# A change to a kernel

A Trainium2 kernel in raw Bass. Each change is traced through the code before it is run; then its result is given, and at the end why.

## The inputs

From the reference program:

~~~python
D_MODEL = 1024
BATCH = 1
SEQ = 512
DEPTH = 1
DEC_BATCH = 8
DEC_SEQ = 4
PAST_LEN = 4096
PAGE_SIZE = 128
HEAD_DIM = 64
Q_BLOCK = 128
NSA_HEADS = 8
NSA_KV_GROUPS = 2
NSA_HPG = NSA_HEADS // NSA_KV_GROUPS
CMP_LEN = 32
CMP_STRIDE = 16
CMP_HIDDEN = 2 * HEAD_DIM
SLC_LEN = 64
SLC_TOPN = 16
SLC_Q_BLOCK = 64
NSA_WIN = 512
FORCE_BONUS = 1.0e4
RWKV_HEADS = 8
RWKV_W = RWKV_HEADS * HEAD_DIM
R_DECAY = 64
R_ICLR = 64
R_GATE = 128
SHIFT_W = 3 * RWKV_W + R_DECAY + R_ICLR + R_GATE
GN_EPS = 64e-5
DIL_CONFIGS = ((128, 1), (512, 4), (2048, 16))
DIL_HPG = 4
DIL_HEADS = DIL_HPG * len(DIL_CONFIGS)
DIL_W = DIL_HEADS * HEAD_DIM
FF_HIDDEN = -(-8 * D_MODEL // (3 * 256)) * 256
NSA_Q = NSA_HEADS * HEAD_DIM
NSA_KV = 2 * NSA_KV_GROUPS * HEAD_DIM
NSA_GATE = 3 * NSA_HEADS
IN_SPLITS = (NSA_Q, NSA_KV, NSA_KV, NSA_KV, NSA_GATE, SHIFT_W, DIL_W, DIL_W, DIL_W, 3 * D_MODEL)
IN_W = sum(IN_SPLITS)
DEEPNORM_ALPHA = (2 * DEPTH) ** 0.25
DEEPNORM_BETA = (8 * DEPTH) ** -0.25
~~~

The reference program's inputs, by name, type and shape:

~~~text
x_prompt: float32 [1, 512, 1024]
x_sample: float32 [8, 4, 1024]
cache_nsa_cmp: float32 [1, 320, 2, 2, 128, 64]
cache_nsa_slc: float32 [1, 320, 2, 2, 128, 64]
cache_nsa_win: float32 [1, 8, 2, 2, 512, 64]
state_rwkv: float32 [1, 8, 8, 64, 64]
state_rwkv_shift: float32 [1, 8, 1, 1792]
cache_dil0: float32 [1, 8, 2, 4, 128, 64]
cache_dil1: float32 [1, 8, 2, 4, 512, 64]
cache_dil2: float32 [1, 8, 2, 4, 2048, 64]
page_table: int32 [8, 32]
c_prompt: float32 [1, 1024]
c_sample: float32 [8, 1024]
w_ada: float32 [1, 1024, 6144]
b_ada: float32 [1, 6144]
w_in: float32 [1, 1024, 8472]
phi_w1: float32 [1, 2, 32, 64, 128]
phi_pe: float32 [1, 2, 32, 64]
phi_w2: float32 [1, 2, 128, 64]
rw_mu: float32 [1, 1792]
rw_w0: float32 [1, 512]
rw_w2: float32 [1, 64, 512]
rw_a0: float32 [1, 512]
rw_a2: float32 [1, 64, 512]
rw_g2: float32 [1, 128, 512]
rw_kk: float32 [1, 512]
rw_ka: float32 [1, 512]
rw_rk: float32 [1, 8, 64]
rw_gn_g: float32 [1, 512]
rw_gn_b: float32 [1, 512]
w_br_a: float32 [1, 512, 1024]
w_br_b: float32 [1, 512, 1024]
w_br_c: float32 [1, 256, 1024]
w_o: float32 [1, 1024, 1024]
ln1_g: float32 [1, 1024]
ln1_b: float32 [1, 1024]
ln2_g: float32 [1, 1024]
ln2_b: float32 [1, 1024]
w_ffn1: float32 [1, 1024, 5632]
w_ffn2: float32 [1, 2816, 1024]
~~~

## The kernel

This version passes the check below. Parts that the changes do not touch are left out, as marked.

~~~python
import math
from contextlib import ExitStack
import numpy as np
import concourse.bass as bass
from concourse import mybir
P = 128
D = 1024
KD = D // P
SEQ = 512
DB, DT = 8, 4
NS = DB * DT
NT = SEQ + NS
# ... lines 13 to 19 left out
SHIFT_W = 1792
# ... lines 21 to 25 left out
DIL = ((128, 1), (512, 4), (2048, 16))
# ... lines 27 to 32 left out
I32 = mybir.dt.int32
# ... lines 34 to 65 left out
class Chain:
    def __init__(self, eng, sem):
        self.eng, self.sem, self.n = eng, sem, 0
    def __call__(self, ins):
        ins.then_inc(self.sem, 1)
        self.n += 1
        self.eng.wait_ge(self.sem, self.n)
# ... lines 73 to 82 left out
def sb_maker(nc, ctx, phase):
    return lambda name, shape, dt=F32: ctx.enter_context(nc.sbuf_tensor(f"{phase}_{name}", shape, dt))
def ps_maker(nc, ctx, phase):
    return lambda name, shape: ctx.enter_context(nc.psum_tensor(f"{phase}_{name}", shape, F32))
def conditioning(nc, a, m):
    with ExitStack() as ctx:
        sem, sb, ps = (f(nc, ctx, "ada") for f in (sem_maker, sb_maker, ps_maker))
# ... lines 90 to 101 left out
        loaded, xloaded, ploaded = sem("loaded"), sem("xloaded"), sem("ploaded")
# ... lines 103 to 105 left out
        vch, modulated, high = sem("vch"), sem("modulated"), sem("high")
# ... lines 107 to 210 left out
def split_high(eng, hi, x):
    return eng.tensor_copy(hi, x)
def split_low(eng, lo, x, hi):
    return eng.tensor_tensor(lo, x, hi.bitcast(F32), ALU.subtract)
# ... lines 215 to 220 left out
def weave(*programs):
    heads = [[next(p), i, p] for i, p in enumerate(programs)]
    while heads:
        first = min(heads, key=lambda x: (x[0], x[1]))
        try:
            first[0] = next(first[2])
        except StopIteration:
            heads.remove(first)
# ... lines 229 to 232 left out
class Projection:
# ... lines 234 to 236 left out
    def __init__(self, nc, a, m, ctx):
        sem, sb, ps = (f(nc, ctx, "inp") for f in (sem_maker, sb_maker, ps_maker))
# ... lines 239 to 254 left out
        self.loaded = [sem(f"w{i}") for i in range(self.NW)]
        self.high, self.low, self.done, self.evac, self.turned, self.kept, self.sig = (
            sem(s) for s in ("high", "low", "done", "evac", "turned", "kept", "sig"))
# ... lines 258 to 261 left out
        self.ch = sem("ch")
# ... lines 263 to 268 left out
    def sync(self, sp):
        a = self.a
        w_r = a["w_in"][0].rearrange("(k p) n -> p k n", p=P)
        def load(n):
            c, t, rows = self.tiles[n]
            if n >= self.NW:
                sp.wait_ge(self.low, n - self.NW + 1)
            sp.dma_start(self.w[:, n % self.NW, :, 0:rows], w_r[:, :, c:c + rows]).then_inc(self.loaded[n % self.NW], 16)
        yield self.at(0) - 2
        for n in range(self.NW):
            load(n)
        for n, (c, t, rows) in enumerate(self.tiles):
            if n + self.NW < len(self.tiles):
                yield self.at(n, -3)
                load(n + self.NW)
            yield self.at(n, KD + 1)
            if n in self.stored_tiles:
                sp.wait_ge(self.evac, 2 * n + 2)
                sp.dma_start(a["PT"][t * P:t * P + rows, :], self.o[0:rows, n % 3, :]).then_inc(self.stored[n % 3], 16)
            if n - 1 in self.turns:
                yield self.at(n, KD + 4)
                self.emit(sp, n - 1)
    def emit(self, sp, n):
        a, t = self.a, self.tiles[n][1]
        if n in self.token:
            i, c = self.token.index(n), TM_TILES.index(t) * P
            sp.wait_ge(self.kept, self.turn_mark(n) + 2)
            sp.dma_start(a["TM"][0:SEQ, c:c + P].rearrange("(t p) c -> p t c", p=P), self.tok[:, i % 2, 0:4, :]).then_inc(self.tstored[i % 2], 16)
            sp.dma_start(a["TM"][SEQ:NT, c:c + P], self.tok[0:NS, i % 2, 4, :]).then_inc(self.tstored[i % 2], 16)
        elif n in self.gates:
            sp.wait_ge(self.sig, 2)
            sp.dma_start(a["GA"][SEQ:NT, :], self.gate[0:NS, 4, :]).then_inc(self.gstored, 16)
        else:
            f = self.shift.index(n)
            sp.wait_ge(self.kept, self.turn_mark(n) + 1)
# ... lines 304 to 313 left out
    def tensor(self, pe):
        ident, acc, o = self.m["ident"], self.acc, self.o
        def turn_prompt(n):
            rows = self.tiles[n][2]
            pe.wait_ge(self.evac, 2 * n + 2)
            if self.turn_mark(n):
                pe.wait_ge(self.kept, self.turn_mark(n))
# ... lines 321 to 323 left out
        def turn_sample(n):
            rows = self.tiles[n][2]
            pe.wait_ge(self.kept, self.turn_mark(n) + 1)
            pe.transpose(self.tb[0:NS, 0:rows], o[0:rows, n % 3, SEQ:NT], ident[0:rows, 0:rows]).then_inc(self.turned, 1)
        def turn_shift(n):
            pe.wait_ge(self.evac, 2 * n + 2)
            if self.turn_mark(n):
                pe.wait_ge(self.kept, self.turn_mark(n))
# ... lines 332 to 352 left out
    def scalar(self, act):
        nc, m = self.nc, self.m
        def cast(n):
            rows = self.tiles[n][2]
            act.wait_ge(self.loaded[n % self.NW], 16 * (n // self.NW + 1))
            if n >= 2:
                act.wait_ge(self.done, 2 * (n - 1))
            nc.scalar.activation(self.wh[:, n % 2, :, 0:rows], self.w[:, n % self.NW, :, 0:rows], ACT.Copy).then_inc(self.high, 1)
        def keep_prompt(n):
# ... lines 362 to 374 left out
            x.then_inc(self.kept, 1)
        def keep_sample(n):
            act.wait_ge(self.turned, self.turn_mark(n) + 2)
            if n in self.token:
                i = self.token.index(n)
                nc.scalar.activation(self.tok[0:NS, i % 2, 4, :], self.tb[0:NS, 0:P], ACT.Copy).then_inc(self.kept, 1)
            else:
                nc.scalar.activation(self.gate[0:NS, 4, :], self.tb[0:NS, 0:24], ACT.Sigmoid).then_inc(self.kept, 1)
                act.sem_inc(self.sig, 1)
                act.wait_ge(self.kept, self.turn_mark(n) + 2)
# ... lines 385 to 387 left out
        for n, (c, t, rows) in enumerate(self.tiles):
# ... lines 389 to 400 left out
            for h in range(2):
                act.wait_ge(self.done, 2 * n + 1 + h)
                nc.scalar.activation(self.o[0:rows, n % 3, h * HN:(h + 1) * HN], self.acc[0:rows, h, 0:HN], ACT.Copy).then_inc(self.evac, 1)
    def vector(self, dve):
        for n, (c, t, rows) in enumerate(self.tiles):
            yield self.at(n - 1, -0.4) if n else self.at(0) - 0.9
            dve.wait_ge(self.high, n + 1)
            split_low(dve, self.wl[:, n % 2, :, 0:rows], self.w[:, n % self.NW, :, 0:rows], self.wh[:, n % 2, :, 0:rows]).then_inc(self.low, 1)
# ... lines 409 to 440 left out
        src = a["cache_nsa_win" if name == "win" else f"cache_{name}"][0].rearrange("b v h t d -> (b v h) (t d)")
        dst = a[f"o_{name}_s"][0].rearrange("b v h t d -> (b v h) (t d)")
# ... lines 443 to 446 left out
def shift_caches(eng, proj, a, copied):
    pieces = cache_pieces(a)
    first, last = 15, len(proj.tiles) - 2
    for i, (dst, src) in enumerate(pieces):
        n = first + i * (last - first) // len(pieces)
        yield proj.at(n)
        eng.wait_ge(proj.done, 2 * n)
        eng.dma_start(dst, src).then_inc(copied, 16)
# ... lines 455 to 460 left out
CH = 64
NCH = SEQ // CH
HALF_LIFE = math.exp(-0.5)
NL = 6
ITER = 18
PROLOGUE = 17
# ... lines 467 to 472 stand in the diff
        self.nc, self.a, self.m, self.proj = nc, a, m, proj
        self.masks, self.reset = sb("masks", [P, 10, CH]), sb("reset", [P, 4 * P])
        self.w2, self.g2 = sb("w2", [P, 512]), sb("g2", [P, 512])
        self.omka, self.eps = sb("omka", [P, 4]), sb("eps", [P, 1])
# ... lines 477 to 502 left out
        self.consts, self.sht, self.ch, self.free = (sem(n) for n in ("consts", "sht", "ch", "free"))
        self.pbl, self.mixed, self.squashed, self.lora, self.lorad, self.squares, self.summed, self.rooted = (
            sem(n) for n in ("pbl", "mixed", "squashed", "lora", "lorad", "squares", "summed", "rooted"))
        self.bonused, self.bsum, self.cumd, self.exps, self.final, self.turned, self.tkept = (
            sem(n) for n in ("bonused", "bsum", "cumd", "exps", "final", "turned", "tkept"))
# ... lines 508 to 510 left out
        self.s0, self.x1, self.x1k, self.osp, self.ok, self.u, self.uk, self.sd, self.sk, self.od, self.oadd, self.cch = (
            sem(n) for n in ("s0", "x1", "x1k", "osp", "ok", "u", "uk", "sd", "sk", "od", "oadd", "cch"))
# ... lines 513 to 530 left out
    def sync(self, sp):
        a = self.a
        yield -16
        sp.dma_start(self.shs, a["state_rwkv_shift"][0].rearrange("b o w -> (b o) w")).then_inc(self.consts, 16)
        sp.dma_start(self.w2[0:64, :], a["rw_w2"][0]).then_inc(self.consts, 16)
        sp.dma_start(self.w2[64:128, :], a["rw_a2"][0]).then_inc(self.consts, 16)
        sp.dma_start(self.g2[:, :], a["rw_g2"][0]).then_inc(self.consts, 16)
        sp.dma_start(self.masks[:, :, :], a["c_masks"].rearrange("l p q -> p l q")).then_inc(self.consts, 16)
        sp.dma_start(self.reset[:, :], a["c_reset"]).then_inc(self.consts, 16)
        pt = a["PT"][TILE0["pb"] * P:TILE0["pb"] * P + SHIFT_W, :].rearrange("(n p) t -> p n t", p=P)
        for e in range(5):
            yield (-0.1, 5)[e] if e < 2 else self.e_at(e, -3)
            if e == 0:
                for s in range(3):
                    sp.wait_ge(self.proj.stored[s], 16 * len(range(s, 14, 3)))
                sp.dma_start(self.pbt[:, :, 1:NS + 1], pt[:, :, SEQ:NT]).then_inc(self.pbl, 16)
                continue
            sp.wait_ge(self.mixed, 2 * e)
            t = e - 1
            if t == 0:
                sp.dma_start(self.pbt[:, :, 1:P + 1], pt[:, :, 0:P]).then_inc(self.pbl, 16)
                yield 10
                sp.wait_ge(self.dqk, 6)
                for q in range(6):
                    sp.dma_start(a["DQ"][:, q, :], self.dq[q]).then_inc(self.dqs, 16)
            else:
                sp.dma_start(self.pbt[:, :, :], pt[:, :, t * P - 1:(t + 1) * P]).then_inc(self.pbl, 16)
        yield start_of(5) + 1
        sp.wait_ge(self.fink, 1)
        sp.dma_start(a["o_rwkv_p"][0, 0].rearrange("h i j -> i h j"), self.so).then_inc(self.m["prompt_state_out"], 16)
    def pool(self, pool):
        yield 0
        pool.memset(self.S[:, :, :], 0.0).then_inc(self.s0, 1)
        yield 10.5
        pool.wait_ge(self.dqs, 96)
        self.sample.load(pool)
        yield start_of(5)
        self.sample.store(pool)
# ... lines 569 to 657 left out
    def prepare_vector(self, dve):
# ... lines 659 to 667 left out
        for e in range(5):
# ... lines 669 to 738 left out
            if t >= 2:
                dve.wait_ge(self.od, 2 * (t - 1))
# ... lines 741 to 797 left out
    def chunk_scalar(self, act):
        for t in range(4):
            yield start_of(t) + 8.4
            act.wait_ge(self.akd, t + 1)
            self.nc.scalar.activation(self.akv[:, t % 2, :], self.B[:, 0], ACT.Copy).then_inc(self.akk, 1)
            for l in range(1, NL):
                yield start_of(t) + 9.4 + (l - 1) * 1.8
                act.wait_ge(self.lvx, t * (NL - 1) + l)
                self.nc.scalar.activation(self.X, self.blocks(self.B[:, 0]), ACT.Copy).then_inc(self.xk, 1)
# ... lines 807 to 848 left out
    def state_tensor(self, pe):
        pos, at, C, S = self.pos, self.at, self.C, self.S
        hc = lambda h: slice(h * HD, (h + 1) * HD)
        pc = lambda h: slice(pos(h) * HD, (pos(h) + 1) * HD)
        for c in range(NCH):
# ... lines 854 to 861 left out
            else:
                pe.wait_ge(self.sk, c)
                pe.wait_ge(self.oadd, c)
# ... lines 865 to 888 left out
            pe.wait_ge(self.ok, c + 1)
            for h in range(8):
# ... lines 891 to 893 left out
                i = pe.matmul(o, vt[cb, hc(h)], ark[cb, pos(h), :], start=False, stop=True)
            i.then_inc(self.od, 1)
        yield start_of(5)
        pe.wait_ge(self.sk, NCH)
# ... lines 898 to 901 left out
    def state_scalar(self, act):
        c = Chain(act, self.sach)
        nc, C = self.nc, self.C
        for n in range(NCH):
# ... lines 906 to 908 left out
            if n:
                act.wait_ge(self.od, n)
            nc.scalar.activation(self.U[cb, :], C[cb, 0], ACT.Copy, scale=-1.0).then_inc(self.uk, 1)
            act.wait_ge(self.osp, n + 1)
            nc.scalar.activation(self.m["obT"][:, :, n * CH:(n + 1) * CH], C[:, 1, 0:4 * CH].rearrange("p (f c) -> p f c", f=4),
                                 ACT.Copy).then_inc(self.ok, 1)
        yield start_of(5) + 0.4
        act.wait_ge(self.fin, 1)
        c(nc.scalar.activation(self.so, self.D[0:HD, :].rearrange("p (h j) -> p h j", h=8), ACT.Copy))
        act.sem_inc(self.free, 1)
        act.sem_inc(self.fink, 1)
    def state_vector(self, dve):
        C, S = self.C, self.S
        c_ = Chain(dve, self.cch)
        hp = lambda x: x.rearrange("p (a c) -> p a c", a=2)
        f4 = lambda x: x[:, 0:4 * CH].rearrange("p (f c) -> p f c", f=4)
        for c in range(NCH):
# ... lines 926 to 934 left out
            dve.tensor_tensor(S[:, :, :], S[:, :, :], self.gam[:, t % 2, :, c % 2:c % 2 + 1].to_broadcast([P, 4, HD]), ALU.mult).then_inc(self.sk, 1)
            yield self.c_at(c, 4.2)
            dve.wait_ge(self.od, c + 1)
            oc = self.m["obT"][:, :, c * CH:(c + 1) * CH]
            dve.tensor_tensor(oc, oc, f4(C[:, 1]), ALU.add).then_inc(self.oadd, 1)
# ... lines 940 to 945 stand in the diff
            w, cols = self.width(e), self.cols(e)
            o = m["obT"][:, :, cols]
            if e == 0:
                yield start_of(5) + 11
                pe.wait_ge(self.sample.back, 16)
# ... lines 951 to 955 left out
            if e:
                pe.wait_ge(self.oadd, 2 * e)
# ... lines 958 to 968 left out
    def norm_scalar(self, act):
        c = Chain(act, self.nach)
# ... lines 971 to 977 left out
    def norm_vector(self, dve):
        c = Chain(dve, self.nch)
# ... lines 980 to 1012 left out
class SampleRecurrence:
    HR = HD // 2
    HH = HR // 2
    def __init__(self, nc, a, m, ot, sem, sb):
# ... lines 1017 to 1024 left out
        self.loaded, self.ch, self.done, self.back = (sem(s) for s in ("sloaded", "sch", "sdone", "sback"))
    def load(self, sp):
        st, HR = self.a["state_rwkv"][0].rearrange("b h i j -> (b h) i j"), self.HR
        for ih in range(2):
            sp.dma_start(self.S[ih * 64:ih * 64 + 64], st[:, ih * HR:(ih + 1) * HR, :]).then_inc(self.loaded, 16)
            for b in range(DB):
                p0 = ih * 64 + b * 8
                rows = self.a["DQ"][b * DT:(b + 1) * DT]
                for t in range(DT):
                    sp.dma_start(self.q[t][p0:p0 + 8], rows[t, 0:5].rearrange("q (h d) -> h q d", h=8)).then_inc(self.loaded, 16)
                sp.dma_start(self.vs[p0:p0 + 8], rows[:, 5, :].rearrange("t (h d) -> h t d", h=8)[:, :, ih * HR:(ih + 1) * HR]).then_inc(self.loaded, 16)
    def vector(self, dve, start, pace):
        B = [P, self.HH, HD]
        over_i = lambda x: x.unsqueeze(1).to_broadcast(B)
        over_j = lambda x: x.unsqueeze(2).to_broadcast(B)
        c = Chain(dve, self.ch)
        for t in range(DT):
            r, d, k, kk, b = (self.q[t][:, j, :] for j in range(5))
            for i in range(2):
                at = start + pace * (2 * t + i)
                half = slice(i * self.HH, (i + 1) * self.HH)
                S, sa, v, o, tmp = self.S[:, half, :], self.sa[:, half], self.vs[:, t, half], self.o[:, t, half], self.tmp
                yield at
                if t == 0 and i == 0:
                    dve.wait_ge(self.loaded, 16 * (2 + 2 * DB * (DT + 1)))
                c(dve.tensor_tensor(tmp, S, over_i(kk), ALU.mult))
                yield at + 0.1 * pace
                c(dve.tensor_reduce(sa, tmp, AX, ALU.add))
                yield at + 0.2 * pace
                c(dve.tensor_tensor(S, S, over_i(d), ALU.mult))
                yield at + 0.3 * pace
                c(dve.tensor_tensor(tmp, over_j(sa), over_i(b), ALU.mult))
                yield at + 0.4 * pace
                c(dve.tensor_tensor(S, S, tmp, ALU.subtract))
                yield at + 0.5 * pace
                c(dve.tensor_tensor(tmp, over_j(v), over_i(k), ALU.mult))
                yield at + 0.6 * pace
                c(dve.tensor_tensor(S, S, tmp, ALU.add))
                yield at + 0.7 * pace
                c(dve.tensor_tensor(tmp, S, over_i(r), ALU.mult))
                yield at + 0.8 * pace
                c(dve.tensor_reduce(o, tmp, AX, ALU.add))
        dve.sem_inc(self.done, 1)
# ... lines 1068 to 1078 left out
def project_and_mix(nc, a, m):
    with ExitStack() as ctx:
        sem, sb = (f(nc, ctx, "rws") for f in (sem_maker, sb_maker))
        proj = Projection(nc, a, m, ctx)
        mix = Mixer(nc, a, m, ctx, proj)
        mix.sample = SampleRecurrence(nc, a, m, mix.ot, sem, sb)
# ... lines 1085 to 1091 stand in the diff
            def _(pe):
                weave(proj.tensor(pe), mix.prepare_tensor(pe), mix.chunk_tensor(pe), mix.state_tensor(pe), mix.norm_tensor(pe))
            @block.scalar
            def _(act):
                weave(proj.scalar(act), mix.prepare_scalar(act), mix.chunk_scalar(act), mix.state_scalar(act), mix.norm_scalar(act))
# ... lines 1097 to 1106 stand in the diff
    NX = 256 + SEQ // 16
    def __init__(self, nc, a, m, ctx):
        sem, sb, ps = (f(nc, ctx, "cmp") for f in (sem_maker, sb_maker, ps_maker))
        self.nc, self.a, self.m = nc, a, m
# ... lines 1111 to 1113 left out
        self.nwin = lambda s: self.NX - 1 if s == DB - 1 else NC_S
        self.mark, n = [], 0
        for s, c in self.work:
            self.mark.append(n)
            n += 2 * self.nhalf(s)
# ... lines 1119 to 1128 stand in the diff
        sb("pad", [P, 8])
        m["R"] = self.first = first = sb("R", [P, 4, 2, 1024])
        second = m["hT"][:, :, :].rearrange("p k t -> p (k t)")[:, 0:4096]
        self.w1 = second.rearrange("p (v c h) -> p v c h", v=2, c=16)
        second = second.rearrange("p (r h n) -> p r h n", r=2, h=2)
# ... lines 1134 to 1176 stand in the diff
                col = TM_COL["cmp"] + c * HD
                pool.dma_start(self.Rp[0:32, c % 2, :].rearrange("c (l d) -> c l d", l=16),
                               a["TM"][0:SEQ, col:col + HD].rearrange("(c l) d -> c l d", l=16)).then_inc(self.gotp[c % 2], 16)
        pool.wait_ge(self.turned, self.read(DB * 4 - 5))
        t = TILE0["qa"] * P
        qA, kvA = (self.first[:, i].rearrange("p h n -> p (h n)") for i in range(2))
        for g in range(GRP):
            pool.dma_start(qA[g * HD:(g + 1) * HD].rearrange("p (n t) -> p n t", n=HPG),
                           a["PT"][t + g * 256:t + (g + 1) * 256, 0:SEQ].rearrange("(n d) t -> d n t", d=HD)).then_inc(self.m["pat_q"], 16)
        for i, (name, col) in enumerate((("kvs", "slc"), ("kvw", "win"))):
            t = TILE0[name] * P
            pool.dma_start(kvA[:, i * SEQ:(i + 1) * SEQ], a["PT"][t:t + P, 0:SEQ]).then_inc(self.m["pat_in"], 16)
            c = TM_COL[col] + P
            pool.dma_start(kvA[:, 1024 + i * 512:1024 + (i + 1) * 512].rearrange("p (k c) -> p k c", k=4),
                           a["TM"][0:SEQ, c:c + P].rearrange("(k p) c -> p k c", p=P)).then_inc(self.m["pat_in"], 16)
        pool.wait_ge(self.turned, self.read(DB * 4 - 1))
        dist = self.first[:, 2:4].rearrange("p i h n -> p (i h n)")
        pool.dma_start(dist[:, 0:SEQ], a["c_dist"][0]).then_inc(self.m["pat_in"], 16)
        pool.dma_start(dist[:, 4 * SEQ:4 * SEQ + 128].rearrange("p (n k) -> p n k", n=4), a["c_distc"].rearrange("n p k -> p n k")).then_inc(self.m["pat_in"], 16)
    def arrived(self, w):
        return 32 * (w // self.NR + 1)
    def tensor(self, pe):
        m, pT, pH, pK, hid, w2 = self.m, self.pT, self.pH, self.pK, self.hid, self.w2
        def turn(w):
            s, c = self.work[w]
            pe.wait_ge(self.got[w % self.NR], self.arrived(w))
            k = self.mark[w]
            for h in range(self.nhalf(s)):
                r = self.rows(h)
                x = self.R(w)[:, h, :] if h < 2 else self.Rp[0:r, c % 2, :]
                if h == 2:
                    pe.wait_ge(self.gotp[c % 2], 16 * (c // 2 + 1))
                for kq in range(2):
                    if k >= 4:
                        pe.wait_ge(self.kept, k - 3)
# ... lines 1212 to 1214 left out
                    i.then_inc(self.turned, 1)
                    k += 1
        def hidden(w):
            s, c = self.work[w]
# ... lines 1219 to 1225 stand in the diff
                xh, xl = self.RTh[:, w % 2, q % 8, x], self.RTl[:, w % 2, q % 8, x]
                for n, (l, r) in enumerate(((hi, xh), (hi, xl), (lo, xh))):
                    i = pe.matmul(pH[:, w % 2, 0:nw], l, r, start=(q == 0 and n == 0), stop=(q == 15 and n == 2))
            i.then_inc(self.hd, 1)
        def project(w):
# ... lines 1231 to 1233 left out
            if w >= 2:
                pe.wait_ge(self.ok, w - 1)
            nw = self.nwin(s)
            if v == 0:
                i = pe.matmul(pK[g * HD:(g + 1) * HD, w % 2, 0:nw], w2[:, 0, :], hid[:, w % 2, 0:nw], start=True, stop=True)
            else:
                for h in range(self.nhalf(s)):
                    n = (P, NC_S - P, NC_P)[h]
                    i = pe.matmul(pK[0:n, w % 2, h * HD:(h + 1) * HD], hid[:, w % 2, h * P:h * P + n], w2[:, 1, :], start=True, stop=True)
            i.then_inc(self.od, 1)
        yield -1
        turn(0)
        yield -0.5
        pe.wait_ge(self.loaded, 32)
        pe.transpose(pK[:, 0, 256:288], self.per[:, :], m["ident"][0:32, 0:32]).then_inc(self.pet, 1)
        for w in range(len(self.work)):
# ... lines 1250 to 1273 stand in the diff
        yield len(self.work)
        project(len(self.work) - 1)
    def keep_at(self, w):
        s, c = self.work[w]
# ... lines 1278 to 1281 left out
    def scalar(self, act):
        nc = self.nc
        def high(w):
            if w >= 2:
                act.wait_ge(self.hd, w - 1)
            for k, at, x in self.keep_at(w):
                act.wait_ge(self.turned, k + 1)
                nc.scalar.activation(self.RTh[at], x, ACT.Copy).then_inc(self.high, 1)
        yield -0.9
        high(0)
        for w, (s, c) in enumerate(self.work):
            if w + 1 < len(self.work):
                yield w + 0.1
                high(w + 1)
            yield w + 0.85
# ... lines 1297 to 1304 stand in the diff
        act.wait_ge(self.m["pat_q"], 32)
        qA = self.first[:, 0].rearrange("p h n -> p (h n)").rearrange("p (n t) -> p n t", n=HPG)
        for h, slope in enumerate(slopes(GRP * HPG)):
# ... lines 1308 to 1331 stand in the diff
        def result(w):
            s, c = self.work[w]
            v, g = c // 2, c % 2
            pK = self.pK
            dve.wait_ge(self.od, w + 1)
            nw = self.nwin(s)
            if v == 0:
                gp = slice(g * HD, (g + 1) * HD)
                if s == DB - 1:
                    dve.tensor_copy(m["kcT"][gp, DB, 0:NC_P], pK[gp, w % 2, 256:256 + NC_P])
                dve.tensor_copy(m["kcT"][gp, s, 0:NC_S], pK[gp, w % 2, 0:NC_S]).then_inc(self.ok, 1)
            else:
                for h in range(self.nhalf(s)):
                    n = (P, NC_S - P, NC_P)[h]
                    dst = m["vc"][0:n, s, h, g * HD:(g + 1) * HD] if h < 2 else m["vc"][0:n, DB, 0, g * HD:(g + 1) * HD]
                    i = dve.tensor_copy(dst, pK[0:n, w % 2, h * HD:(h + 1) * HD])
                i.then_inc(self.ok, 1)
        yield -2.9
        weights(0)
        yield -0.8
        for x in self.keep_at(0):
# ... lines 1353 to 1359 stand in the diff
                    yield w + 0.12 + 0.1 * j
# ... lines 1361 to 1372 stand in the diff
        yield len(self.work) + 0.5
        result(len(self.work) - 1)
class Dilated:
    PIECE = 2048
    NB = 3
    NEW = 32
    def __init__(self, nc, a, m, ctx, cmp):
        sem, sb = (f(nc, ctx, "sdi") for f in (sem_maker, sb_maker))
# ... lines 1381 to 1393 left out
        self.oo = cmp.dbias[:, :, :].rearrange("p g n -> p (g n)")[:, 0:DT * HD].rearrange("p (t d) -> p t d", t=DT)
        self.tmp = m["ocT"][:, :, :].rearrange("p k t -> p (k t)")[:, 0:1024]
        (self.fl, self.qtr, self.qk, self.qd, self.loaded, self.sx, self.ex, self.ch, self.fin, self.ft, self.used, self.jch, self.qsp, self.zeroed,
         self.low, self.turned, self.least, self.top, self.wx, self.parts, self.whole) = (
            sem(n) for n in ("fl", "qtr", "qk", "qd", "loaded", "sx", "ex", "ch", "fin", "ft", "used", "jch", "qsp", "zeroed",
# ... lines 1399 to 1404 left out
    def load(self, eng, i):
        g, v, p = self.order[i]
        cache, done, buf = self.a[f"cache_dil{g}"][0], self.here[i % self.NB], self.kv[:, i % self.NB]
        for h in range(4):
            for s in range(4):
# ... lines 1410 to 1417 left out
                eng.dma_start(dst, src).then_inc(done, 16)
    def sync(self, sp):
        a, m = self.a, self.m
        t = TILE0["qc"] * P
        sp.dma_start(self.qf, a["PT"][t:t + 768, SEQ:NT].rearrange("(n p) t -> p n t", p=P)).then_inc(self.fl, 16)
        sp.dma_start(self.bias[:, :, :, :], a["c_dbias"]).then_inc(self.loaded, 16)
        self.load(sp, 0)
        self.load(sp, 1)
        sp.wait_ge(self.zeroed, 1)
        for g in range(3):
            for v in range(2):
                c = TM_COL["kc" if v == 0 else "vc"] + 256 * g
                for h in range(4):
                    sp.dma_start(self.new[NS * h:NS * (h + 1):4, g, v], a["TM"][SEQ:NT, c + h * HD:c + (h + 1) * HD].rearrange("(b i) d -> b i d", i=DT)
                                 ).then_inc(self.loaded, 16)
        for i in range(2, len(self.order)):
            if i == 2:
                sp.wait_ge(self.qd, 1)
            if i >= self.NB:
                sp.wait_ge(self.used, i - self.NB + 1)
            self.load(sp, i)
# ... lines 1439 to 1445 left out
    def tensor(self, pe):
# ... lines 1447 to 1462 left out
        pe.wait_ge(cmp.ok, u)
# ... lines 1464 to 1466 left out
        pe.wait_ge(cmp.ok, u + 1)
# ... lines 1468 to 1472 left out
        pe.wait_ge(cmp.ok, u + 3)
# ... lines 1474 to 1479 left out
        pe.wait_ge(cmp.ok, len(cmp.work))
# ... lines 1481 to 1494 left out
    def vector(self, dve):
# ... lines 1496 to 1500 left out
        dve.tensor_copy(self.pick.rearrange("p t (b s) -> p t b s", s=4),
                        m["ident"][0:NS, 0:NS].rearrange("p (b t) -> p t b", t=DT).unsqueeze(3).to_broadcast([NS, DT, DB, 4])).then_inc(self.qk, 1)
        yield 0.3
        dve.wait_ge(self.qtr, 1)
        dve.tensor_scalar(qt[:, 0:512], cmp.pH[0:NS, 1, :], HD ** -0.5, None, ALU.mult).then_inc(self.qk, 1)
        dve.tensor_scalar(qt[:, 512:768], cmp.pK[0:NS, 1, 0:256], HD ** -0.5, None, ALU.mult).then_inc(self.qk, 1)
# ... lines 1507 to 1512 left out
        ident = m["ident"][:, :].rearrange("p (j n) -> p j n", n=4)
# ... lines 1514 to 1537 left out
        for i, (g, v, p) in enumerate(self.order):
# ... lines 1539 to 1543 left out
            for j, (y, k, n) in enumerate(pieces):
                yield step(1.1 * n / 4)
                if i == 0 and j == 0:
                    dve.wait_ge(self.loaded, 16 * (1 + 24))
# ... lines 1548 to 1584 left out
    def join(self, dve):
# ... lines 1586 to 1590 left out
        dve.tensor_copy(self.four[:, NS:].rearrange("p (j n) -> p j n", n=4), self.four[:, 0:NS].unsqueeze(2).to_broadcast([DT, NS, 4])).then_inc(self.least, 1)
        yield u + 2.5
        dve.wait_ge(self.turned, 2)
        dve.tensor_tensor(st[:, 3], self.side(u + 1)[:, 0:DT].unsqueeze(1).to_broadcast([P, 3, DT]), st[:, 0], ALU.subtract).then_inc(self.top, 1)
# ... lines 1595 to 1631 left out
def trunk(nc, a, m):
# ... lines 1633 to 1642 left out
    with ExitStack() as ctx:
        sem, sb, ps = (f(nc, ctx, "trk") for f in (sem_maker, sb_maker, ps_maker))
# ... lines 1645 to 1680 left out
        prm, modT, ident = m["prm"], m["modT"], m["ident"]
        loaded = [sem(f"w{i}") for i in range(3)]
        gl = [[sem(f"g{i}{b}") for b in range(3)] for i in range(2)]
        w0high, w0low, summed, gated, mhigh = (sem(x) for x in ("w0high", "w0low", "summed", "gated", "mhigh"))
        xhigh, xlow, whigh, wlow, ohigh, olow, sig, adone, used, merged, gput, gkept, ch, ach = (sem(s) for s in (
# ... lines 1686 to 1749 left out
        turned = pz[:, 4:6, :].rearrange("p b (k t) -> p (b k) t", k=4)
# ... lines 1751 to 2310 left out
def prompt_attention(nc, a, m):
# ... lines 2312 to 2325 left out
    with ExitStack() as ctx:
        sem, sb, ps = (f(nc, ctx, "pat") for f in (sem_maker, sb_maker, ps_maker))
# ... lines 2328 to 2348 left out
        loadedC, qs, sc, added, topped, ex, weighed, scaled, tr, ka, kd, pv, okept, ch = (
# ... lines 2350 to 2369 left out
        def copied(eng, w):
# ... lines 2371 to 2629 left out
    dst = m["ringA"][:, 2 * v + b // 4, :].rearrange("p (b g c) -> p b g c", b=4, g=GRP)[:, b % 4]
    pool.dma_start(dst, a["cache_nsa_win"][0, b, v].rearrange("g (p l) d -> p g (l d)", l=4)).then_inc(m["win_in"][v], 16)
class SampleAttention:
    R = 11
    NK = 8
    def __init__(self, nc, a, m, ctx):
        sem, sb, ps = (f(nc, ctx, "sna") for f in (sem_maker, sb_maker, ps_maker))
# ... lines 2637 to 2656 left out
        self.pK, self.pS, self.pO, self.pM = ps("pK", [P, 3, 512]), ps("pS", [P, 2, 512]), ps("pO", [P, 512]), ps("pM", [P, 2, 512])
# ... lines 2658 to 2662 left out
        self.got = [sem(f"got{i}") for i in range(self.R)]
# ... lines 2664 to 2706 left out
    def pool(self, pool):
        a, idx = self.a, self.m["idx"]
        src = a["cache_nsa_slc"][0].rearrange("n v g (c l) d -> (n v g c) (l d)", l=16)
        pool.memset(self.QD[:, :, :], 0.0).then_inc(self.qz, 1)
        pool.memset(self.QP[:, :, :, :], 0.0).then_inc(self.qz, 1)
        for i, (x, b, h) in enumerate(self.pieces):
            if i < 4:
                continue
            if i == self.R - 2:
                pool.wait_ge(self.cs, 1)
            elif i == self.R - 1:
                pool.wait_ge(self.co, 1)
            if i >= self.R:
                y, c, k = self.pieces[i - self.R]
                if y == "wk":
                    pool.wait_ge(self.wkfree, c + 1)
                elif y == "wv":
                    pool.wait_ge(self.wvfree, c + 1)
                elif y == "K":
                    pool.wait_ge(self.kfree, 8 * (c // 4) + 4 * k + c % 4 + 1)
                else:
                    pool.wait_ge(self.vfree, 2 * (c // 4) + k + 1)
            if i >= 6:
                pool.wait_ge(self.got[(i - 2) % self.R], self.arrived(self.pieces[i - 2]))
            for g in range(GRP):
                pool.indirect_dma_start(out=self.slot((x, b, h))[:, g * 1024:(g + 1) * 1024], out_offset=None, in_=src,
                                        in_offset=bass.IndirectOffsetOnAxis(ap=idx[:, g + (2 if x == "V" else 0), 2 * b + h:2 * b + h + 1], axis=0),
                                        ).then_inc(self.got[i % self.R], 16)
    def sync(self, sp):
        for dst, src in ((self.wbias, self.a["c_wbias"]), (self.base, self.a["c_base"])):
            for r in range(2):
                sp.dma_start(dst[:, r * 256:(r + 1) * 256].rearrange("p (t c) -> p t c", t=2),
                             src.rearrange("p (t r c) -> p r t c", r=2, t=2)[:, r]).then_inc(self.biases, 16)
    def tensor(self, pe):
        m, QD, KT, pK, pS, pM, ident = self.m, self.QD, self.KT, self.pK, self.pS, self.pM, self.m["ident"]
# ... lines 2742 to 2748 left out
        for x in self.steps:
# ... lines 2750 to 2867 left out
            elif x[0] == "V":
# ... lines 2869 to 2873 left out
                if t == 0:
                    for b in range(4):
                        piece = ("V", 4 * g + b, h)
                        pe.wait_ge(self.got[self.place[piece] % self.R], self.arrived(piece))
# ... lines 2878 to 2899 left out
    def keep(self, eng, x):
        k = self.turn[x]
        eng.wait_ge(self.turned, k + 1)
        if x[0] in ("WK", "K"):
            n = self.key[x]
            if n >= self.NK:
                eng.wait_ge(self.scored, (n - self.NK) // 4 + 1)
            return self.KT[:, n % self.NK, :], self.pK[:, k % 3]
        if x[0] == "X":
            if x[1] >= 3:
                eng.wait_ge(self.vd, x[1] - 2)
            return self.pT[:, x[1] % 3, :], self.pK[:, k % 3]
        return self.pw[:, x[1], :], self.pK[:, k % 3]
    def scalar(self, act):
        nc = self.nc
        for x in self.steps:
            if x[0] in ("WK", "K", "X") and self.by_act(x) and x[0] != "X":
                dst, src = self.keep(act, x)
                nc.scalar.activation(dst, src, ACT.Copy).then_inc(self.eva, 1)
# ... lines 2919 to 2926 left out
            elif x[0] == "X":
# ... lines 2928 to 2933 left out
                if self.by_act(x):
                    dst, src = self.keep(act, x)
                    nc.scalar.activation(dst, src, ACT.Copy).then_inc(self.eva, 1)
            elif x[0] == "F":
                act.wait_ge(self.ft, x[1] + 1)
                self.place_out(lambda dst, src: nc.scalar.activation(dst, src, ACT.Copy), x[1], 1).then_inc(self.a1, 1)
# ... lines 2940 to 3070 left out
def sample_attention(nc, a, m):
    with ExitStack() as ctx:
        sna = SampleAttention(nc, a, m, ctx)
        with nc.Block() as block:
# ... lines 3075 to 3084 left out
                sna.tensor(pe)
            @block.scalar
            def _(act):
                sna.scalar(act)
            @block.vector
# ... lines 3090 to 3095 stand in the diff
            return ctx.enter_context(nc.sbuf_tensor(name, shape, dt))
        m = {
            "w0": nc.alloc_sbuf_tensor_at("w0", [P, 10 * P], F32, offset=W0_AT),
            "ident": sb("ident", [P, P]), "headones": sb("headones", [P, P]),
            "prm": sb("prm", [P, NPROW]), "gateP": sb("gateP", [P, 4, 24]),
# ... lines 3101 to 3106 stand in the diff
            m["obT"] = mixer.enter_context(nc.sbuf_tensor("obT", [P, 4, NT], F32))
            with ExitStack() as first:
                for name in ("hh", "hl"):
                    m[name] = first.enter_context(nc.sbuf_tensor(name, [P, KD, NT], F32R))
                for phase in FIRST:
                    phase(nc, a, m)
            for name, chunks in (("oaT", 4), ("ocT", 2)):
                m[name] = mixer.enter_context(nc.sbuf_tensor(name, [P, chunks, NT], F32))
            with ExitStack() as nsa:
                m["hT"] = nsa.enter_context(nc.sbuf_tensor("hT", [P, KD, NT], F32))
                m["kcT"] = nsa.enter_context(nc.sbuf_tensor("kcT", [P, DB + 1, 256], F32))
                m["vc"] = nsa.enter_context(nc.sbuf_tensor("vc", [P, DB + 1, 2, P], F32))
                m["idx"] = nsa.enter_context(nc.sbuf_tensor("idx", [P, 4, 2 * DB], I32))
                m["pat_q"], m["pat_in"] = (nsa.enter_context(nc.semaphore(n)) for n in ("pat_q", "pat_in"))
                for phase in NSA[:1]:
                    phase(nc, a, m)
                for name, shape in (("ringA", [P, 4, 2048]), ("qd", [P, HPG, NS]), ("qx", [P, HPG, NS]), ("gd", [P, 2, 3]), ("cbias", [P, NC_S]), ("same", [P, P]),
                                    ("forced", [P, NBLK]), ("ctab", [P, 8]), ("nb", [P, 2, 2, NS]), ("ovl", [P, 2, NBLK]),
                                    ("KN", [P, 2, NS]), ("VN", [NS, 2, P])):
                    m[name] = nsa.enter_context(nc.sbuf_tensor(name, shape, F32))
                m["sna_in"] = nsa.enter_context(nc.semaphore("sna_in"))
                m["win_in"] = [nsa.enter_context(nc.semaphore(f"win_in{v}")) for v in range(2)]
# ... lines 3129 to 3132 left out
def finish(nc, a, m):
    with nc.Block() as block:
        @block.sync
        def _(sp):
            sp.wait_ge(m["copied"], 16 * len(cache_pieces(a)))
# ... lines 3138 to 3140 left out
def constants():
# ... lines 3142 to 3149 left out
    c["lane"] = (np.arange(P, dtype=np.int32) % 8).reshape(P, 1)
    rel = np.arange(P)[:, None] - np.arange(SEQ)[None, :] + SEQ - P
    ok = [rel >= 0] + [(rel >= 0) & (rel <= w) & (rel % d == 0) for w, d in DIL]
    c["dist"] = np.stack([np.where(o, rel, BIG) for o in ok]).astype(np.float32)
# ... lines 3154 to 3169 left out
    for g in range(2):
        ok = (b[None, :] == 4 * g + r[:, None] // 32) & (n[None, :] <= q[:, None])
# ... lines 3172 to 3178 left out
    for g, (_, d) in enumerate(DIL):
        rel = np.where(old, 128 + t - i, t - n) if g == 0 else np.where(old, d * (128 - i), 0)
        ok = np.where(old, (i >= t) | (g > 0), (s == 0) & ((n <= t) if g == 0 else (n == t)))
# ... lines 3182 to 3218 left out
~~~

## The check

Each version is built for the chip and then run in the instruction-level simulator with its race detector on. The run must end, and the outputs must be finite and agree with the reference within bounds. A version can fail by a data race, a semaphore race, a deadlock, NaN or inf, wrong values, a read of memory that it has not written, or a refusal by the build. The simulator fills memory that was never written with NaN and refuses most reads of bytes that still belong to an earlier tile.

## Change 1, to the kernel above

~~~diff
--- before.py
+++ after.py
@@ -467,6 +467,13 @@
 PACE = 2.5
 def start_of(t):
     return PROLOGUE + ITER * t
+def gather_pages(pool, a, idx, dst, got, s, c):
+    src = a["cache_nsa_cmp"][0].rearrange("n v g (c l) d -> (n v g c) (l d)", l=16)
+    for h in range(2):
+        pool.indirect_dma_start(
+            out=dst[:, h, :], out_offset=None, in_=src,
+            in_offset=bass.IndirectOffsetOnAxis(ap=idx[:, c, 2 * s + h:2 * s + h + 1], axis=0),
+        ).then_inc(got, 16)
 class Mixer:
     def __init__(self, nc, a, m, ctx, proj):
         sem, sb, ps = (f(nc, ctx, "rw") for f in (sem_maker, sb_maker, ps_maker))
@@ -940,6 +947,33 @@
     ORDER = (1, 2, 3, 4, 0)
     def n_at(self, e, j):
         return start_of(e + 1) + (2.4, 3.4, 10)[j] if e else start_of(5) + 12 + 2 * j
+    def retired(self, eng):
+        eng.wait_ge(self.sk, NCH)
+        eng.wait_ge(self.oadd, NCH)
+    def early_sync(self, sp):
+        a, m = self.a, self.m
+        yield -15
+        sp.dma_start(m["pages"][:, :], a["page_lanes"]).then_inc(m["pages_in"], 16)
+        sp.dma_start(m["lane"][:, :], a["c_lane"]).then_inc(m["pages_in"], 16)
+        yield start_of(5) + 3
+        self.retired(sp)
+        w1 = a["phi_w1"][0].rearrange("v l d h -> v (l d) h").rearrange("v (c p) h -> p v c h", p=P)
+        sp.dma_start(m["first_w1"][:, :, :], w1[:, 0]).then_inc(m["w1_in"], 16)
+    def early_vector(self, dve):
+        m, pt = self.m, self.m["pages"]
+        ch = Chain(dve, m["pages_done"])
+        yield start_of(5) - 2
+        dve.wait_ge(m["pages_in"], 32)
+        ch(dve.tensor_scalar(pt[:, :], pt[:, :], 32.0, None, ALU.mult))
+        ch(dve.tensor_tensor(pt[:, :], pt[:, :], m["lane"][:, 0:1].to_broadcast([P, 2 * DB]), ALU.add))
+        for c in range(4):
+            dve.tensor_scalar(m["pageidx"][:, c, :], pt[:, :], float(8 * c), None, ALU.add).then_inc(m["pages_ready"], 1)
+    def early_pool(self, pool):
+        yield start_of(5) + 4
+        self.retired(pool)
+        pool.wait_ge(self.m["pages_ready"], 4)
+        for w in range(3):
+            gather_pages(pool, self.a, self.m["pageidx"], self.m["first_pages"][:, (w + 2) % 4], self.m[f"got{w}"], 0, w)
     def norm_tensor(self, pe):
         m, D, ones = self.m, self.D, self.m["headones"]
         for i, e in enumerate(self.ORDER):
@@ -1085,7 +1119,7 @@
         with nc.Block() as block:
             @block.sync
             def _(sp):
-                weave(proj.sync(sp), mix.sync(sp))
+                weave(proj.sync(sp), mix.sync(sp), mix.early_sync(sp))
                 proj.finish(sp)
                 sp.wait_ge(m["prompt_state_out"], 16)
             @block.tensor
@@ -1097,10 +1131,10 @@
             @block.vector
             def _(dve):
                 weave(proj.vector(dve), mix.prepare_vector(dve), mix.chunk_vector(dve), mix.state_vector(dve), mix.norm_vector(dve),
-                      mix.sample.vector(dve, PROLOGUE + 6, 10))
+                      mix.sample.vector(dve, PROLOGUE + 6, 10), mix.early_vector(dve))
             @block.gpsimd
             def _(pool):
-                weave(mix.pool(pool), shift_caches(pool, proj, a, m["copied"]))
+                weave(mix.pool(pool), shift_caches(pool, proj, a, m["copied"]), mix.early_pool(pool))
 class Compression:
     NSEQ = DB
     NR = 6
@@ -1119,10 +1153,8 @@
         self.w1h, self.w1l = sb("w1h", [P, 2, 16, P], F32R), sb("w1l", [P, 2, 16, P], F32R)
         self.w2 = sb("w2", [P, 2, HD])
         self.per = sb("per", [32, P])
-        self.peT = sb("peT", [P, 32])
         self.hc = sb("hc", [P, 2])
-        self.pt = sb("pt", [P, 2 * DB], I32)
-        self.lane = sb("lane", [P, 1], I32)
+        sb("gap", [P, 56])
         self.zero = sb("zero", [P, 16])
         self.hid = sb("hid", [P, 2, self.NX])
         self.dbias = sb("dbias", [P, 3, 129])
@@ -1134,43 +1166,34 @@
         self.R = lambda w: first[:, (w % 6 + 2) % 4] if w % 6 < 4 else second[:, w % 6 - 4]
         self.Rp = m["oaT"][:, :, :].rearrange("p k t -> p (k t)")[:, 0:2048].rearrange("p (i n) -> p i n", i=2)
         self.RTh, self.RTl = sb("RTh", [P, 2, 8, self.NX + 1], F32R), sb("RTl", [P, 2, 8, self.NX + 1], F32R)
-        self.hrow = self.dbias[:, :, :].rearrange("p g n -> p (g n)")[0:1, 0:2 * P]
         self.pT = ps("pT", [P, 4, 512])
         self.pH = ps("pH", [P, 2, 512])
         self.pK = ps("pK", [P, 2, 512])
-        (self.wfree, self.loaded, self.idx, self.ix, self.pet, self.pek, self.hcd, self.hck, self.turned, self.high,
+        (self.wfree, self.loaded, self.idx, self.ix, self.pet, self.pek, self.hck, self.turned, self.high,
          self.kept, self.hd, self.act, self.od, self.ok) = (sem(s) for s in (
-             "wfree", "loaded", "idx", "ix", "pet", "pek", "hcd", "hck", "turned", "high", "kept", "hd", "act", "od", "ok"))
-        self.pages, self.hcr, self.hcs = sem("pages"), sem("hcr"), sem("hcs")
-        self.w1in = [sem(f"w1in{v}") for v in range(2)]
-        self.got = [sem(f"got{i}") for i in range(self.NR)]
+             "wfree", "loaded", "idx", "ix", "pet", "pek", "hck", "turned", "high", "kept", "hd", "act", "od", "ok"))
+        self.w1in = sem("w1in")
+        self.got = [m[f"got{i}"] if i < 3 else sem(f"got{i}") for i in range(self.NR)]
         self.gotp = [sem(f"gotp{i}") for i in range(2)]
     def sync(self, sp):
         a = self.a
-        sp.dma_start(self.pt[:, :], a["page_lanes"]).then_inc(self.pages, 16)
-        sp.dma_start(self.lane[:, :], a["c_lane"]).then_inc(self.pages, 16)
         w1 = a["phi_w1"][0].rearrange("v l d h -> v (l d) h").rearrange("v (c p) h -> p v c h", p=P)
-        sp.dma_start(self.w1[:, 0], w1[:, 0]).then_inc(self.w1in[0], 16)
         sp.dma_start(self.per[:, :], a["phi_pe"][0].rearrange("v l d -> (v l d)").rearrange("(c p) -> c p", p=P)).then_inc(self.loaded, 16)
-        sp.dma_start(self.w1[:, 1], w1[:, 1]).then_inc(self.w1in[1], 16)
+        sp.dma_start(self.w1[:, 1], w1[:, 1]).then_inc(self.w1in, 16)
         sp.dma_start(self.w2[:, :, :], a["phi_w2"][0].rearrange("v h d -> h v d")).then_inc(self.loaded, 16)
     def read(self, w):
         return self.mark[w] + 2 * self.nhalf(self.work[w][0])
     def pool(self, pool):
         a = self.a
-        src = a["cache_nsa_cmp"][0].rearrange("n v g (c l) d -> (n v g c) (l d)", l=16)
-        pool.wait_ge(self.idx, 5)
+        pool.wait_ge(self.idx, 1)
         for w, (s, c) in enumerate(self.work):
+            if w < 3:
+                continue
             if w >= self.NR:
                 pool.wait_ge(self.turned, self.read(w - self.NR))
-            elif w == 4:
+            elif w == 5:
                 pool.wait_ge(self.wfree, 2)
-                pool.wait_ge(self.hcr, 1)
-            for h in range(2):
-                pool.indirect_dma_start(
-                    out=self.R(w)[:, h, :], out_offset=None, in_=src,
-                    in_offset=bass.IndirectOffsetOnAxis(ap=self.m["idx"][:, c, 2 * s + h:2 * s + h + 1], axis=0),
-                ).then_inc(self.got[w % self.NR], 16)
+            gather_pages(pool, a, self.m["idx"], self.R(w), self.got[w % self.NR], s, c)
             if s == DB - 1:
                 if c >= 2:
                     pool.wait_ge(self.turned, self.read(w - 2))
@@ -1219,7 +1242,7 @@
             pe.wait_ge(self.kept, self.read(w))
             if w >= 2:
                 pe.wait_ge(self.act, w - 1)
-            nw = self.nwin(s) + 1
+            nw = 258 + w if w in (0, 2) else self.nwin(s) + 1
             for q in range(16):
                 lo, hi = self.w1l[:, c // 2, q, :], self.w1h[:, c // 2, q, :]
                 x = slice(q // 8, q // 8 + nw)
@@ -1250,24 +1273,12 @@
             yield w
             if w + 1 < len(self.work):
                 turn(w + 1)
-            if w == 0:
-                yield 0.15
-                pe.wait_ge(self.pek, 1)
-                for v in range(2):
-                    pe.wait_ge(self.w1in[v], 16)
-                    for c in range(16):
-                        i = pe.matmul(pK[0:1, 0, v * P:(v + 1) * P], self.peT[:, v * 16 + c:v * 16 + c + 1], self.w1[:, v, c, :], start=(c == 0), stop=(c == 15))
-                i.then_inc(self.hcr, 1)
             yield w + 0.2
             if w in (0, 2):
                 pe.wait_ge(self.wfree, w // 2 + 1)
+            if w == 0:
+                pe.wait_ge(self.pek, 1)
             hidden(w)
-            if w == 0:
-                yield 0.87
-                pe.wait_ge(self.hcs, 1)
-                for v in range(2):
-                    i = pe.transpose(pK[:, 0, 300 + v:301 + v], self.hrow[:, v * P:(v + 1) * P], m["ident"][0:1, 0:1])
-                i.then_inc(self.hcd, 1)
             yield w + 0.9
             if w:
                 project(w - 1)
@@ -1297,8 +1308,9 @@
             act.wait_ge(self.hd, w + 1)
             if w >= 2:
                 act.wait_ge(self.od, w - 1)
-            if w == 0:
-                act.wait_ge(self.hck, 1)
+            if w in (0, 2):
+                nc.scalar.activation(self.hc[:, w // 2:w // 2 + 1], self.pH[:, 0, 256 + w:257 + w], ACT.Copy).then_inc(self.hck, 1)
+                act.wait_ge(self.hck, w // 2 + 1)
             nc.scalar.activation(self.hid[:, w % 2, 0:self.nwin(s)], self.pH[:, w % 2, 0:self.nwin(s)], ACT.Gelu_apprx_tanh,
                                  bias=self.hc[:, c // 2:c // 2 + 1]).then_inc(self.act, 1)
         yield len(self.work) + 1
@@ -1308,24 +1320,20 @@
             x = qA[h // HPG * HD:(h // HPG + 1) * HD, h % HPG, :]
             nc.scalar.activation(x, x, ACT.Copy, scale=-HD ** -0.5 / slope)
     def vector(self, dve):
-        m, pt = self.m, self.pt
+        m = self.m
         ch = Chain(dve, self.ix)
         yield -3
-        dve.wait_ge(self.pages, 32)
-        ch(dve.tensor_scalar(pt[:, :], pt[:, :], 32.0, None, ALU.mult))
-        ch(dve.tensor_tensor(pt[:, :], pt[:, :], self.lane[:, 0:1].to_broadcast([P, 2 * DB]), ALU.add))
-        for c in range(4):
-            dve.tensor_scalar(m["idx"][:, c, :], pt[:, :], float(8 * c), None, ALU.add).then_inc(self.idx, 1)
-        dve.wait_ge(self.idx, 4)
-        dve.sem_inc(self.idx, 1)
+        dve.tensor_copy(m["idx"][:, :, :], m["pageidx"][:, :, :]).then_inc(self.idx, 1)
         ch(dve.memset(self.zero[:, :], 0.0))
         for x in (self.RTh, self.RTl):
-            ch(dve.tensor_copy(x[:, :, :, 256], self.zero[:, :].rearrange("p (s k) -> p s k", s=2)))
+            ch(dve.tensor_copy(x[:, 1, :, 256], self.zero[:, 0:8]))
+            ch(dve.tensor_copy(x[:, 0, :, 260], self.zero[:, 0:8]))
             ch(dve.tensor_copy(x[:, :, :, self.NX], self.zero[:, :].rearrange("p (s k) -> p s k", s=2)))
         def weights(v):
-            dve.wait_ge(self.w1in[v], 16)
-            ch(split_high(dve, self.w1h[:, v], self.w1[:, v]))
-            split_low(dve, self.w1l[:, v], self.w1[:, v], self.w1h[:, v]).then_inc(self.wfree, 1)
+            w1 = self.w1[:, 1] if v else m["first_w1"][:, :, :]
+            dve.wait_ge(self.w1in if v else m["w1_in"], 16)
+            ch(split_high(dve, self.w1h[:, v], w1))
+            split_low(dve, self.w1l[:, v], w1, self.w1h[:, v]).then_inc(self.wfree, 1)
         def low(k, at, x):
             dve.wait_ge(self.high, k + 1)
             split_low(dve, self.RTl[at], x, self.RTh[at]).then_inc(self.kept, 1)
@@ -1353,7 +1361,9 @@
             low(*x)
         yield -0.45
         dve.wait_ge(self.pet, 1)
-        dve.tensor_copy(self.peT[:, :], self.pK[:, 0, 256:288]).then_inc(self.pek, 1)
+        pe = self.pK[:, 0, 256:288].rearrange("p (n k) -> p k n", k=8)
+        ch(split_high(dve, self.RTh[:, 0, :, 256:260], pe))
+        split_low(dve, self.RTl[:, 0, :, 256:260], pe, self.RTh[:, 0, :, 256:260]).then_inc(self.pek, 1)
         for w in range(len(self.work)):
             if w + 1 < len(self.work):
                 for j, x in enumerate(self.keep_at(w + 1)):
@@ -1361,12 +1371,7 @@
                     low(*x)
             if w == 0:
                 yield 0.6
-                dve.wait_ge(self.hcr, 1)
-                dve.tensor_copy(self.hrow, self.pK[0:1, 0, 0:2 * P]).then_inc(self.hcs, 1)
                 weights(1)
-                yield 0.88
-                dve.wait_ge(self.hcd, 1)
-                dve.tensor_copy(self.hc[:, :], self.pK[:, 0, 300:302]).then_inc(self.hck, 1)
             if w:
                 yield w + 0.95
                 result(w - 1)
@@ -3090,6 +3095,9 @@
             def _(dve):
                 sna.vector(dve)
 W0_AT = 224128
+PAGE_AT = 228608
+R_AT = 117056
+W1_AT = 177568
 def build(nc, a):
     with ExitStack() as ctx:
         def sb(name, shape, dt=F32):
@@ -3101,6 +3109,13 @@
             "cT": sb("cT", [P, KD, 32]),
             "modT": sb("modT", [P, MODT, 1 + DB]),
         }
+        m["pageidx"] = nc.alloc_sbuf_tensor_at("pageidx", [P, 4, 2 * DB], I32, offset=PAGE_AT)
+        m["pages"] = nc.alloc_sbuf_tensor_at("pages", [P, 2 * DB], I32, offset=PAGE_AT + 256)
+        m["lane"] = nc.alloc_sbuf_tensor_at("lane", [P, 1], I32, offset=PAGE_AT + 320)
+        m["first_pages"] = nc.alloc_sbuf_tensor_at("first_pages", [P, 4, 2, 1024], F32, offset=R_AT)
+        m["first_w1"] = nc.alloc_sbuf_tensor_at("first_w1", [P, 16, P], F32, offset=W1_AT)
+        for name in ("pages_in", "pages_done", "pages_ready", "got0", "got1", "got2", "w1_in"):
+            m[name] = ctx.enter_context(nc.semaphore(name))
         for name in ("copied", "shift_rows_out", "token_rows_out", "sample_state_out", "prompt_state_out", "y_out0", "w0_in"):
             m[name] = ctx.enter_context(nc.semaphore(name))
         with ExitStack() as mixer:
~~~

### Trace

1. Hunks in order.
- `gather_pages`: two `indirect_dma_start` per call, +16 each on a passed semaphore.
- Mixer: `retired`, `early_sync` (loads `pages`, `lane`, later `first_w1`), `early_vector` (builds `pageidx`), `early_pool` (gathers items 0 to 2 into `first_pages`).
- The three early programs enter the weaves of sync, vector and gpsimd.
- Compression: `peT`, `pt`, `lane` go, `gap` [P, 56] comes; `hrow`, `hcd`, `hcr`, `hcs`, `pages` go; `w1in` becomes one semaphore; `got0..2` come from `m`.
- Its `sync` loses three loads; its `pool` starts at w = 3.
- `hidden`: widths 258 and 260 at w = 0 and 2.
- The `hc` matmuls and transposes go; scalar copies `pH[:, 0, 256 + w]` into `hc`.
- Vector: index copy, new zero columns, `weights(0)` from `first_w1`, positional columns into RTh/RTl slot 0.
- `build`: fixed-address tensors at PAGE_AT, R_AT, W1_AT and seven semaphores.

2. Index arithmetic. `early_vector` waits `pages_in` at 32, which is both loads of 16. The two in-place operations are chained through `pages_done`. Four `tensor_scalar` each add 1 to `pages_ready`, and `early_pool` waits for 4. The later copy into `m["idx"]` runs on the engine that produced `pageidx`, after many waits, and raises `idx` to 1, which `pool` awaits. This closes.

3. Page tensor addresses. `w0` covers 224128 to 224128 + 5120 = 229248. `pageidx` covers 228608 to 228864, `pages` ends at 228928 and `lane` at 228932, all inside the last 640 bytes of `w0`. Does a `w0` load meet them? The load is left out. The copy into `m["idx"]` fits a load after Compression, but no printed line decides it.

4. Counts for gathered pages. Items 0 to 2 each give 2 x 16 = 32 on `got0..got2`. `turn(0)` waits `arrived(0)` = 32. Item 6 reuses `got0`: `arrived(6)` = 64, and its DMA waits on `turned`, which needs the first 32. Items 3 and 4 use `first` slot (3+2)%4 = 1 and `second` slot 0. Item 4 lies in `second[0]`, which holds `w1[:, 0]` by view; that half is no longer loaded there. Item 5 lies on `w1[:, 1]` and waits `wfree` 2, raised after `weights(1)` has read it. This closes.

5. Positional term. The transpose gives column v*16 + c. The view `(n k) -> k n`, k=8, puts column 8n + k at `RTh[:, 0, k, 256 + n]`. At w = 0, output column 256 reads column 256 + q//8, thus n = 0, 1, which is v = 0. At w = 2, output column 258 reads n = 2, 3, which is v = 1. Highest column read: w = 0 gives 1 + 257 = 258, w = 2 gives 1 + 259 = 260. Columns 256 to 259 come from `pek`, and 260 is zeroed. Slot 1 at w = 1 reads up to 256, also zeroed. At w = 4 column 256 of slot 0 holds a finite positional value and touches only output 255, while `hid` takes 0:255. For s = 7 the width is 288 and column 288 is zero. Widths fit one 512-column bank.

6. Semaphores of that term. PE waits `pek` before `hidden(0)`. ACT waits `hd`, copies column 256 or 258, waits `hck` 1 or 2, then runs the activation with that bias. PE reuses `pH[:, 0]` only after `act` w - 1, raised behind the copy on the strict-FIFO ScalarE queue. No wait is left on `hcr`, `hcs` or `hcd`. This closes.

7. Layout of Compression. Removed: 128 + 64 + 4 bytes; `gap` gives 224 = 128 + 64 + 32, which fits a `lane` rounded up to 32, so R keeps its place. Is R_AT = 117056 that place? The preceding allocations are partly left out, but `first_pages` must alias `self.first`, since `turn(0)` reads `first[:, 2]` and the early gather wrote `first_pages[:, 2]`. With R there, R ends at 117056 + 4*2*1024*4 = 149824. Only views stand between R and the next `sb` line.

8. RTh and RTl follow. Each is 2*8*289*4 = 18496 bytes, a multiple of 32. RTh covers 149824 to 168320, RTl 168320 to 186816. Slot 1 of RTl starts at 168320 + 9248 = 177568, exactly W1_AT. So `first_w1` (8192 bytes, to 185760) lies on RTl slot 1. The agreement to the byte also supports the address used for R.

9. Who writes RTl slot 1 before `weights(0)` has read `first_w1`? At `yield -3` the vector program runs, for `x in (self.RTh, self.RTl)`, `x[:, 1, :, 256]` from zero and `x[:, :, :, self.NX]` from zero. `weights(0)` comes after `yield -2.9`. A row of slot 1 is 1156 bytes. Column 256 is at 1156k + 1024: 1024 for k = 0, 4492 for k = 3, 7960 for k = 6. All are below 8192. Column 288 is at 1156k + 1152, up to 8088 for k = 6. So 14 floats per partition of `first_w1` are hit, in all 128 partitions.

10. Is the load ordered with those zeros? It is `sp.dma_start(m["first_w1"][:, :, :], w1[:, 0]).then_inc(m["w1_in"], 16)` in `early_sync`. The only printed wait on it is `dve.wait_ge(self.w1in if v else m["w1_in"], 16)` inside `weights`, behind the zeroing on the same queue. The mixer's sync program ends on `prompt_state_out`, another semaphore. The Trainium skill's page "DMA: Bandwidth & Descriptors" says that only a DMA's full semaphore increment shows its data landed, and that the same queue gives no completion order. A wait on the semaphore of a DMA issued before it, as that one is, therefore does not cover it, and neither does a block end by itself. `proj.finish` is left out; it belongs to the projection, and its printed uses name no `w1_in`. The zero writes and the DMA write touch the same bytes with no printed wait on `w1_in` between them: likely a write-write race.

11. Consequence beyond the race. If the DMA lands first, 14 weights per partition are zeros when `split_high` reads them, so the hidden layer of v = 0 is wrong. If it lands last, the pad zeros are lost before use: column 256 of RTl slot 1 would hold a weight, harmless for s < 7. The value fault is secondary to the missing order.

12. Remaining places. The early gathers wait `sk` and `oadd` at 8, but which mixer tensors lie at 117056 to 149824 and at 177568 is left out. `low(1)` writes RTl slot 1 from w = 0 onward, after `weights(0)` on the same engine with `ch` and later operations between. Sync and pool waits at `start_of(5)` + 3 and + 4 depend on vector work that does not wait on them, so no cycle appears.

13. Weighing. The layout sums place `first_w1` on RTl slot 1, and the zeroing writes there before any wait on `w1_in`. A missing order would be met at the first Compression vector instructions, ahead of any comparison of outputs. Wrong values stand second, should some unseen line order the load. The forecast is a data race.

Verdict before the run: it fails with a data race (chance of passing: 7 in 100).

### Result

The version read memory that it had not written, or went out of bounds.

~~~text
RuntimeError: Attempt to read data for sbuf tensor first_w1_54 (id: 17) accessed memory that's potentially conflicting with
  - cmp_RTl (line 84, 
~~~

## Trying a fix

Steps 8 and 9 found it: `cmp_RTl` slot 1 is zeroed over `first_w1` before `weights(0)` reads it; the message is cut after "line 84,". Those zeros must follow that read. Likely the same slip: `cmp_R` reads bytes written as `first_pages`, so one tensor must serve both.

~~~diff
--- before.py
+++ after.py
@@ -1160,5 +1160,6 @@
         self.dbias = sb("dbias", [P, 3, 129])
         sb("pad", [P, 8])
-        m["R"] = self.first = first = sb("R", [P, 4, 2, 1024])
+        sb("R", [P, 4, 2, 1024])
+        m["R"] = self.first = first = m["first_pages"]
         second = m["hT"][:, :, :].rearrange("p k t -> p (k t)")[:, 0:4096]
         self.w1 = second.rearrange("p (v c h) -> p v c h", v=2, c=16)
@@ -1327,7 +1328,8 @@
         ch(dve.memset(self.zero[:, :], 0.0))
         for x in (self.RTh, self.RTl):
-            ch(dve.tensor_copy(x[:, 1, :, 256], self.zero[:, 0:8]))
-            ch(dve.tensor_copy(x[:, 0, :, 260], self.zero[:, 0:8]))
-            ch(dve.tensor_copy(x[:, :, :, self.NX], self.zero[:, :].rearrange("p (s k) -> p s k", s=2)))
+            for col in (260, self.NX):
+                ch(dve.tensor_copy(x[:, 0, :, col], self.zero[:, 0:8]))
+        for col in (256, self.NX):
+            ch(dve.tensor_copy(self.RTh[:, 1, :, col], self.zero[:, 0:8]))
         def weights(v):
             w1 = self.w1[:, 1] if v else m["first_w1"][:, :, :]
@@ -1357,4 +1359,7 @@
         yield -2.9
         weights(0)
+        dve.wait_ge(self.wfree, 1)
+        for col in (256, self.NX):
+            ch(dve.tensor_copy(self.RTl[:, 1, :, col], self.zero[:, 0:8]))
         yield -0.8
         for x in self.keep_at(0):
~~~

`RTl` slot 1 is now first written after `w1_in` and after `wfree` shows both splits of `first_w1` complete. Its zeros still precede, on the same chained queue, the `kept` increments that `hidden(1)` awaits. The pages are written and read through one tensor, while `sb("R")` still reserves the space. The risk lies in unprinted parts: mixer tensors under the early loads, the `w0` load over the page indices, and whether R really begins at 117056. Chance of passing: 77 in 100.

The patched version passed the check.

The pass confirms that zeroing `RTl` slot 1 after `weights(0)` cures the fault; the patched version was not run on a chip. The early prefetches stay. "so one tensor must serve both" is a guess: the message names no `cmp_R`. The wait adds order before the zeros; its need is unproven. Serving R through `first_pages` rests on left-out layout lines.

## Why change 1 failed

The check's text says that most reads of bytes that still belong to an earlier tile are refused. The message reports such a conflict between a read of `first_w1` and `cmp_RTl`, whose zeros had been written over those bytes. Before the change, `w1[:, 0]` was loaded into a view of `m["hT"]`, clear of RTl, so the early zeroing met no weights.

A chip would be harmed too, by the code's own arithmetic (not run): with the load landed first, 14 weights per partition become zero for v = 0.

The trace in hindsight. Steps 10, 11 and 13 went wrong. Steps 8 and 9 had the overlap, the 14 floats and the order "zeros, then `weights(0)`" correctly. Step 11 then called the damaged values "secondary to the missing order", and step 13 put a data race first. It was assumed that the load was unordered against the zeros and would be reported before the read, and no race was reported in this run.

The load is issued back in `early_sync` at `start_of(5) + 3`, in the previous phase. A load that has landed by the time of the zeroing leaves the read on bytes last written through RTl. The message shows that the check refuses such a read, and step 11 considered only the values.

In the patched version the zeroing of RTl slot 1 follows the `w1_in` wait inside `weights(0)`. The zeros that stay ahead of it fall in RTh and RTl slot 0, below 177568.

To carry over. When a prefetch is placed at a fixed address under a later buffer, compute the bytes of every write to that buffer, pads and zeros included. Each write that meets the prefetched bytes must be ordered after the prefetched data has been read, or before the load if its own values are not needed. If such a write can fall between the load and the read, weigh the refused read through the other name as well as a race.
